# A change to a kernel

A Trainium2 kernel in Tile for eight cores. Each change is traced through the code before it is run; then its result is given, and at the end why.

## The inputs

From the reference program:

~~~python
D_MODEL = 1024
BATCH = 1
SEQ = 2048
DEPTH = 1
RET_WIDTH = D_MODEL // 2
RET_HEADS = 4
RET_HEAD_DIM = RET_WIDTH // RET_HEADS
CONV_WIDTH = D_MODEL - RET_WIDTH
CONV_GROUPS = 8
CONV_K = 3
MIX_WIDTH = RET_WIDTH + CONV_WIDTH
IN_COLS = 4 * RET_WIDTH + 3 * CONV_WIDTH
CHUNK = 128
ROPE_BASE = 10000.0
N_GROUPS = 8
EXPERTS_PER_GROUP = 8
N_EXPERTS = N_GROUPS * EXPERTS_PER_GROUP
TOP_K = 2
EXPERT_FF = D_MODEL // 2
MOE_BLOCK = 128
EPS = 1e-6
kernel_name = "hybrid_retention_shortconv_hiermoe"
_drawn_inputs = setup_float32
def setup_float32(seed: int = 0) -> dict:
    key = jax.random.key(0)
    ks = jax.random.split(key, 16)
    f32 = jnp.float32
    nrm = lambda k, shape, scale: jax.random.normal(k, shape, f32) * scale
    return {
        "x": nrm(ks[0], (BATCH, SEQ, D_MODEL), 1.0),
        "norm1_w": 1.0 + nrm(ks[1], (DEPTH, D_MODEL), 0.02),
        "w_in": nrm(ks[2], (DEPTH, D_MODEL, IN_COLS), D_MODEL ** -0.5),
        "ret_gn_w": 1.0 + nrm(ks[3], (DEPTH, RET_WIDTH), 0.02),
        "conv_w": nrm(ks[4], (DEPTH, CONV_K, CONV_WIDTH), CONV_K ** -0.5),
        "w_o": nrm(ks[5], (DEPTH, MIX_WIDTH, D_MODEL), MIX_WIDTH ** -0.5),
        "norm2_w": 1.0 + nrm(ks[6], (DEPTH, D_MODEL), 0.02),
        "router_g_w": nrm(ks[7], (DEPTH, D_MODEL, N_GROUPS), D_MODEL ** -0.5),
        "router_g_b": nrm(ks[8], (DEPTH, N_GROUPS), 0.01),
        "router_e_w": nrm(ks[9], (DEPTH, N_GROUPS, D_MODEL, EXPERTS_PER_GROUP), D_MODEL ** -0.5),
        "router_e_b": nrm(ks[10], (DEPTH, N_GROUPS, EXPERTS_PER_GROUP), 0.01),
        "w_gate": nrm(ks[11], (DEPTH, N_EXPERTS, D_MODEL, EXPERT_FF), D_MODEL ** -0.5),
        "w_up": nrm(ks[12], (DEPTH, N_EXPERTS, D_MODEL, EXPERT_FF), D_MODEL ** -0.5),
        "w_down": nrm(ks[13], (DEPTH, N_EXPERTS, EXPERT_FF, D_MODEL), EXPERT_FF ** -0.5),
        "final_norm_w": 1.0 + nrm(ks[14], (D_MODEL,), 0.02),
    }
def setup_float32(seed=0):
    import zlib
    import numpy as np
    out = dict(_drawn_inputs(seed))
    spreads = {}
    factors = {'ret_gn_w': 4.712,
     'norm2_w': 3.067,
     'router_g_b': 5.147,
     'router_e_b': 5.905,
     'final_norm_w': 2.873}
    for name, (base, spread) in spreads.items():
        noise = np.random.default_rng([zlib.crc32(name.encode()), seed]).standard_normal(out[name].shape)
        drawn = base * np.exp(spread * noise) if base else spread * noise
        out[name] = __import__('jax').numpy.asarray(drawn.astype(out[name].dtype))
    for name, factor in factors.items():
        out[name] = (out[name] * factor).astype(out[name].dtype)
    return out
def setup_inputs():
    return {k: jnp.asarray(v).astype(jnp.bfloat16) for k, v in setup_float32(0).items()}
~~~

## The kernel

This version passes the check below.

~~~python
import numpy as np
import concourse.bass as bass
import concourse.tile as tile
from concourse import mybir
from concourse.replica_groups import get_cc_xor_peer_info
F32 = mybir.dt.float32
BF16 = mybir.dt.bfloat16
F16 = mybir.dt.float16
I32 = mybir.dt.int32
U32 = mybir.dt.uint32
ALU = mybir.AluOpType
ACT = mybir.ActivationFunctionType
AX = mybir.AxisListType
GROUPS = [list(range(8))]
P = 128
D = 1024
EPS = 1e-6
PC = 64
RING1 = 10
RING2 = 6
NSLOT = 8 * PC
def input_shard_spec():
    ax = ("core_a", "core_b", "hbm")
    return {
        "w_gate": (None, ax, None, None),
        "w_up": (None, ax, None, None),
        "w_down": (None, ax, None, None),
    }
def _tables():
    f = np.float32
    half = 64
    inv = (f(10000.0) ** (-np.arange(half, dtype=f) / f(half))).astype(f)
    ang = np.arange(2048, dtype=f)[:, None] * inv[None, :]
    cos, sin = np.cos(ang.astype(np.float64)), np.sin(ang.astype(np.float64))
    rope = np.concatenate([cos, cos, -sin, sin], axis=1).astype(f)
    lg = np.log1p(-(2.0 ** (-5.0 - np.arange(4))))
    i = np.arange(P)
    qdec = np.exp(lg[None, :] * (i[:, None] + 1)) * (P ** -0.5)
    kdec = np.exp(-lg[None, :] * (i[:, None] + 1))
    ident = np.eye(P)
    tri = (i[None, :] >= i[:, None]).astype(f)
    tris = (i[None, :] > i[:, None]).astype(f)
    rowid = i[:, None] + P * np.arange(5)[None, :] + 1
    io8 = np.tile(np.arange(8)[None, :], (P, 1))
    cst = np.concatenate([ident, tri, qdec, kdec, rowid, io8, io8 + 1], axis=1).astype(f)
    cstb = np.concatenate([ident, tris], axis=1).astype(mybir.dt.np(BF16))
    csth = np.tile(np.arange(NSLOT)[None, :], (P, 1)).astype(np.float16)
    coef = np.zeros((8, 33))
    for r in range(8):
        for j in range(r):
            coef[r, j * 4:(j + 1) * 4] = np.exp(lg * 256 * (r - 1 - j))
        coef[r, 32] = 0.0 if r == 0 else 1.0
    coef = np.ascontiguousarray(np.tile(coef[:, None, :], (1, P, 1))).astype(f)
    cd = np.exp(lg * P)
    return rope, cst, cstb, csth, coef, cd
def kernel(tc, ins, outs):
    nc = tc.nc
    out = outs[0]
    rope_np, cst_np, cstb_np, csth_np, coef_np, cd = _tables()
    rope_d = nc.inline_tensor(rope_np, name="rope_tab")
    cst_d = nc.inline_tensor(cst_np, name="cst_tab")
    cstb_d = nc.inline_tensor(cstb_np, name="cstb_tab")
    csth_d = nc.inline_tensor(csth_np, name="csth_tab")
    coef_d = nc.inline_tensor(coef_np, name="coef_tab")
    send_d = nc.dram_tensor("moe_send", [NSLOT, D], BF16)
    recv_d = nc.dram_tensor("moe_recv", [NSLOT, D], BF16)
    acc_d = nc.dram_tensor("moe_acc", [NSLOT + P, D], BF16)
    back_d = nc.dram_tensor("moe_back", [NSLOT, D], BF16)
    x, w_in, w_o = ins["x"], ins["w_in"], ins["w_o"]
    wg_d, wu_d, wd_d = ins["w_gate"], ins["w_up"], ins["w_down"]
    pid = nc.partition_id()
    V, S, G, T = nc.vector, nc.scalar, nc.gpsimd, nc.tensor
    cpool = tc.sbuf_pool(name="const", bufs=1)
    cp = cpool.__enter__()
    wpool = tc.sbuf_pool(name="ring1", bufs=RING1)
    wp = wpool.__enter__()
    mpool = tc.sbuf_pool(name="mix", bufs=1)
    mp = mpool.__enter__()
    SYNC = mybir.DependencyInfo(mybir.DependencyClass.Sync, mybir.DependencyReason.DATA)
    ring = [wp]
    wdma = []
    def wload(view, chain=0):
        w = ring[0].tile([P, 4096], BF16, name="wt", tag="w")
        kk = view.shape[1]
        wv = w[:].rearrange("p (k n) -> p k n", k=kk)
        h = kk // 2
        for i in range(2):
            d = nc.sync.dma_start(out=wv[:, i * h:(i + 1) * h, :], in_=view[:, i * h:(i + 1) * h, :])
            if chain:
                tc.add_manual_dep(d.ins, wdma[-chain].ins.name, SYNC, reason="paced weight loads")
            wdma.append(d)
        return wv
    w_in_v = w_in[0].rearrange("(k p) n -> p k n", p=P)
    w_o_v = w_o[0].rearrange("(k p) n -> p k n", p=P)
    def load_win(j):
        return wload(w_in_v[:, :, j * 512:(j + 1) * 512])
    vecs = cp.tile([28, P], BF16, name="vecs")
    cstb = cp.tile([P, 256], BF16, name="cstb")
    nc.sync.dma_start(out=cstb[:], in_=cstb_d[:, :])
    nc.scalar.dma_start(out=vecs[0:8, :], in_=ins["norm1_w"][0, :].rearrange("(k p) -> k p", p=P))
    nc.scalar.dma_start(out=vecs[8:16, :], in_=ins["norm2_w"][0, :].rearrange("(k p) -> k p", p=P))
    nc.scalar.dma_start(out=vecs[16:28, :], in_=ins["conv_w"][0].rearrange("j (k p) -> (j k) p", p=P))
    x_sb = cp.tile([P, 2, D], BF16, name="x_sb")
    for t in range(2):
        nc.sync.dma_start(out=x_sb[:, t, :], in_=x[0, bass.ds(pid * 256 + t * P, P), :])
    xh = mp.tile([2, D], BF16, name="xh")
    nc.scalar.dma_start(out=xh[:], in_=x[0, bass.ds((pid * 256 + 2046) % 2048, 2), :])
    w_k = load_win(1)
    cst = cp.tile([P, cst_np.shape[1]], F32, name="cst")
    nc.scalar.dma_start(out=cst[:], in_=cst_d[:, :])
    coef = cp.tile([P, 33], F32, name="coef")
    nc.scalar.dma_start(out=coef[:], in_=coef_d[bass.ds(pid, 1), :, :].rearrange("a p c -> (a p) c"))
    rope = mp.tile([P, 2, 256], F32, name="rope")
    nc.scalar.dma_start(out=rope[:], in_=rope_d[bass.ds(pid * 256, 256), :].rearrange("(t p) d -> p t d", p=P))
    w_v = load_win(2)
    w_q = load_win(0)
    w_g = load_win(3)
    w_gc = load_win(5)
    w_u = load_win(6)
    w_gb = load_win(4)
    ident = cst[:, 0:128]
    tri = cst[:, 128:256]
    qdec = cst[:, 256:260]
    kdec = cst[:, 260:264]
    rowid = cst[:, 264:268]
    holeid = cst[:, 268:269]
    io8 = cst[:, 269:277]
    io8p1 = cst[:, 277:285]
    ident_b = cstb[:, 0:128]
    tris_b = cstb[:, 128:256]
    ones_b = cp.tile([P, P], BF16, name="ones_b")
    V.memset(ones_b[:], 1.0)
    mhalf = cp.tile([P, 8], F32, name="mhalf")
    G.memset(mhalf[:], -0.5)
    def late_loads():
        gnw = mp.tile([P, 512], BF16, name="gnw")
        nc.scalar.dma_start(out=gnw[:], in_=ins["ret_gn_w"][0, :].partition_broadcast(P))
        fnw = cp.tile([P, D], BF16, name="fnw")
        nc.scalar.dma_start(out=fnw[:], in_=ins["final_norm_w"][:].partition_broadcast(P))
        rbias = cp.tile([P, 72], BF16, name="rbias")
        nc.scalar.dma_start(out=rbias[:, 0:8], in_=ins["router_g_b"][0, :].partition_broadcast(P))
        nc.scalar.dma_start(out=rbias[:, 8:72], in_=ins["router_e_b"][0].rearrange("g e -> (g e)").partition_broadcast(P))
        rw_b = mp.tile([P, 8, 72], BF16, name="rw_b")
        nc.gpsimd.dma_start(out=rw_b[:, :, 0:8], in_=ins["router_g_w"][0].rearrange("(k p) g -> p k g", p=P))
        for g in range(8):
            nc.gpsimd.dma_start(out=rw_b[:, :, 8 + 8 * g:16 + 8 * g],
                                in_=ins["router_e_w"][0, g].rearrange("(k p) e -> p k e", p=P))
        csth = cp.tile([P, NSLOT], F16, name="csth")
        nc.scalar.dma_start(out=csth[:], in_=csth_d[:, :])
        zero = mp.tile([P, D], BF16, name="zero")
        G.memset(zero[:], 0.0)
        for c in range(5):
            if c < 4:
                nc.gpsimd.dma_start(out=send_d[c * P:(c + 1) * P, :], in_=zero[:])
            nc.gpsimd.dma_start(out=acc_d[c * P:(c + 1) * P, :], in_=zero[:])
        return gnw, fnw, rbias, rw_b, csth
    pA = tc.psum_pool(name="pA", bufs=2)
    psA = pA.__enter__()
    pB = tc.psum_pool(name="pB", bufs=2)
    psB = pB.__enter__()
    pC = tc.psum_pool(name="pC", bufs=2)
    psC = pC.__enter__()
    pMp = tc.psum_pool(name="pM", bufs=1)
    pM = pMp.__enter__()
    def rsqrt(o, i, n, np_=P):
        G.tensor_tensor(out=o, in0=i, in1=mhalf[0:np_, 0:n], op=ALU.pow)
    vps = psA.tile([P, 28], BF16, name="vps", tag="A")
    T.transpose(out=vps[:], in_=vecs[:], identity=ident_b[0:28, 0:28])
    vT = cp.tile([P, 28], F32, name="vT")
    V.tensor_copy(out=vT[:], in_=vps[:])
    xhi = mp.tile([P, 8, 258], BF16, name="xhi", tag="xhi")
    xlo = mp.tile([P, 8, 258], BF16, name="xlo", tag="xlo")
    for k in range(8):
        tp = (psA if k % 2 == 0 else psB).tile([P, 258], BF16, name="tp", tag="A" if k % 2 == 0 else "B")
        T.transpose(out=tp[:, 2:130], in_=x_sb[:, 0, k * P:(k + 1) * P], identity=ident_b)
        T.transpose(out=tp[:, 130:258], in_=x_sb[:, 1, k * P:(k + 1) * P], identity=ident_b)
        T.transpose(out=tp[:, 0:2], in_=xh[:, k * P:(k + 1) * P], identity=ident_b[0:2, 0:2])
        last_xhi = S.activation(out=xhi[:, k, :], in_=tp[:], func=ACT.Copy, scale=vT[:, k:k + 1])
        V.scalar_tensor_tensor(out=xlo[:, k, :], in0=tp[:], scalar=vT[:, k:k + 1], in1=xhi[:, k, :],
                               op0=ALU.mult, op1=ALU.subtract)
    rstd = cp.tile([P, 2], F32, name="rstd")
    rstdh = mp.tile([2, 1], F32, name="rstdh")
    junk = mp.tile([P, D], BF16, name="junk")
    ss = mp.tile([P, 3], F32, name="ss")
    with tc.issue_after(last_xhi.ins):
        for t in range(2):
            S.activation(out=junk[:], in_=x_sb[:, t, :], func=ACT.Square, accum_out=ss[:, t:t + 1])
        S.activation(out=junk[0:2, :], in_=xh[:], func=ACT.Square, accum_out=ss[0:2, 2:3])
    V.tensor_scalar(out=ss[:, 0:2], in0=ss[:, 0:2], scalar1=1.0 / D, scalar2=EPS, op0=ALU.mult, op1=ALU.add)
    V.tensor_scalar(out=ss[0:2, 2:3], in0=ss[0:2, 2:3], scalar1=1.0 / D, scalar2=EPS, op0=ALU.mult, op1=ALU.add)
    rsqrt(rstd[:], ss[:, 0:2], 2)
    rsqrt(rstdh[:], ss[0:2, 2:3], 1, 2)
    V.tensor_tensor(out=rstdh[:], in0=rstdh[:], in1=coef[0:2, 32:33], op=ALU.mult)
    def proj_tok(w, t):
        ps = psA.tile([P, 512], F32, name="pj", tag="A")
        for k in range(8):
            for s, src in enumerate((xhi, xlo)):
                T.matmul(out=ps[:], lhsT=src[:, k, 2 + t * P:2 + (t + 1) * P], rhs=w[:, k, :],
                         start=(k == 0 and s == 0), stop=(k == 7 and s == 1))
        return ps
    sk = mp.tile([P, 2, 4], F32, name="sk")
    sq = mp.tile([P, 2, 4], F32, name="sq")
    for t in range(2):
        V.tensor_scalar(out=sk[:, t, :], in0=kdec, scalar1=rstd[:, t:t + 1], scalar2=None, op0=ALU.mult)
        V.tensor_scalar(out=sq[:, t, :], in0=qdec, scalar1=rstd[:, t:t + 1], scalar2=None, op0=ALU.mult)
    rp = tc.sbuf_pool(name="ropet", bufs=1)
    rpp = rp.__enter__()
    order = {}
    def rope_evac(ps, sc, t, name):
        r = mp.tile([P, 4, P], F32, name=name, tag=name)
        a = rpp.tile([P, 4, P], F32, name="ra", tag="ra")
        V.tensor_tensor(out=a[:], in0=ps[:].rearrange("p (h d) -> p h d", h=4),
                        in1=sc[:, t, :].unsqueeze(2).to_broadcast([P, 4, P]), op=ALU.mult)
        b = rpp.tile([P, 4, P], F32, name="rb", tag="rb")
        V.tensor_tensor(out=b[:], in0=a[:], in1=rope[:, t, 0:128].unsqueeze(1).to_broadcast([P, 4, P]), op=ALU.mult)
        c = rpp.tile([P, 4, P], F32, name="rc", tag="rc")
        G.tensor_tensor(out=c[:, :, 0:64], in0=a[:, :, 64:128],
                        in1=rope[:, t, 128:192].unsqueeze(1).to_broadcast([P, 4, 64]), op=ALU.mult)
        order["pool"] = G.tensor_tensor(out=c[:, :, 64:128], in0=a[:, :, 0:64],
                        in1=rope[:, t, 192:256].unsqueeze(1).to_broadcast([P, 4, 64]), op=ALU.mult)
        order["dve"] = V.tensor_tensor(out=r[:], in0=b[:], in1=c[:], op=ALU.add)
        return r
    kr = [rope_evac(proj_tok(w_k, t), sk, t, f"kr{t}") for t in range(2)]
    with tc.issue_after(order["pool"].ins):
        gnw, fnw, rbias, rw_b, csth = late_loads()
    vv = []
    for t in range(2):
        ps = proj_tok(w_v, t)
        v_t = mp.tile([P, 4, P], F32, name=f"v{t}")
        S.activation(out=v_t[:], in_=ps[:].rearrange("p (h d) -> p h d", h=4), func=ACT.Copy, scale=rstd[:, t:t + 1])
        vv.append(v_t)
    kvA = mp.tile([P, 4, P], F32, name="kvA")
    Tst = mp.tile([P, 4, P], F32, name="Tst")
    for t in range(2):
        ps = psB.tile([P, 4, P], F32, name="kvps", tag="B")
        for h in range(4):
            T.matmul(out=ps[:, h, :], lhsT=kr[t][:, h, :], rhs=vv[t][:, h, :], start=(h == 0), stop=(h == 3),
                     skip_group_check=True)
        if t == 0:
            for h in range(4):
                S.activation(out=kvA[:, h, :], in_=ps[:, h, :], func=ACT.Copy, scale=float(cd[h]))
        else:
            for h in range(4):
                V.tensor_tensor(out=Tst[:, h, :], in0=ps[:, h, :], in1=kvA[:, h, :], op=ALU.add)
                S.activation(out=Tst[:, h, :], in_=Tst[:, h, :], func=ACT.Copy, scale=float(cd[h]))
    strecv = mp.tile([P, 8, 512], F32, name="strecv")
    with tc.collective(replica_groups=GROUPS, shared_outs=[strecv[:]], sems=1) as cc:
        inc = cc.remote_dma_broadcast_einops(strecv[:], Tst[:].rearrange("p h d -> p (h d)"),
                                             remote_sem=cc.sems[0], repeat="R p f -> S p R f")
        cc.wait_inc(cc.sems[0], inc, acquire=[strecv[:]])
    qr = [rope_evac(proj_tok(w_q, t), sq, t, f"qr{t}") for t in range(2)]
    kT, qT, AT = [], [], []
    for t in range(2):
        for nm, srcs, lst in (("kT", kr, kT), ("qT", qr, qT)):
            ps = psB.tile([P, 4, P], F32, name="tr", tag="B")
            for h in range(4):
                T.transpose(out=ps[:, h, :], in_=srcs[t][:, h, :], identity=ident)
            o = mp.tile([P, 4, P], F32, name=f"{nm}{t}")
            S.activation(out=o[:], in_=ps[:], func=ACT.Copy)
            lst.append(o)
    for t in range(2):
        ps = psB.tile([P, 4, P], F32, name="sc", tag="B")
        for h in range(4):
            T.matmul(out=ps[:, h, :], lhsT=kT[t][:, h, :], rhs=qT[t][:, h, :], start=(h == 0), stop=(h == 3),
                     skip_group_check=True)
        a = mp.tile([P, 4, P], F32, name=f"AT{t}", tag=f"kr{t}")
        V.tensor_tensor(out=a[:], in0=ps[:], in1=tri.unsqueeze(1).to_broadcast([P, 4, P]), op=ALU.mult)
        AT.append(a)
    gs = []
    for t in range(2):
        ps = proj_tok(w_g, t)
        g_t = mp.tile([P, 512], F32, name=f"g{t}")
        S.activation(out=g_t[:], in_=ps[:], func=ACT.Silu, scale=rstd[:, t:t + 1])
        G.tensor_tensor(out=g_t[:], in0=g_t[:], in1=gnw[:], op=ALU.mult)
        gs.append(g_t)
    wo = [wload(w_o_v[:, :, n * 512:(n + 1) * 512]) for n in range(2)]
    ew = {}
    def load_part(i, chain=0):
        e, part = divmod(i, 3)
        src = (wg_d, wu_d, wd_d)[part][0, e].rearrange("(k p) n -> p k n", p=P)
        ew[(e, part)] = wload(src, chain)
    for i in range(RING1):
        load_part(i)
    rb = mp.tile([P, 258], F32, name="rb")
    rbp = psB.tile([P, 258], F32, name="rbp", tag="B")
    rcol = mp.tile([P, P], F32, name="rcol")
    for t in range(2):
        V.tensor_copy(out=rcol[:], in_=rstd[:, t:t + 1].to_broadcast([P, P]))
        T.matmul(out=rbp[:, 2 + t * P:2 + (t + 1) * P], lhsT=rcol[:], rhs=ident, start=True, stop=True)
    rcolh = mp.tile([2, P], F32, name="rcolh")
    V.tensor_copy(out=rcolh[:], in_=rstdh[:].to_broadcast([2, P]))
    T.matmul(out=rbp[:, 0:2], lhsT=rcolh[:], rhs=ident[0:2, 0:2], start=True, stop=True)
    V.tensor_copy(out=rb[:], in_=rbp[:])
    rb2 = mp.tile([P, 258], F32, name="rb2")
    G.tensor_tensor(out=rb2[:], in0=rb[:], in1=rb[:], op=ALU.mult)
    mhi = mp.tile([P, 8, 256], BF16, name="mhi")
    mlo = mp.tile([P, 8, 256], BF16, name="mlo")
    cvp = tc.sbuf_pool(name="convt", bufs=2)
    cvt = cvp.__enter__()
    def proj_ch(w, m):
        ps = psA.tile([P, 258], F32, name="pc", tag="A")
        for k in range(8):
            for s, src in enumerate((xhi, xlo)):
                T.matmul(out=ps[:], lhsT=w[:, k, m * P:(m + 1) * P], rhs=src[:, k, :],
                         start=(k == 0 and s == 0), stop=(k == 7 and s == 1))
        return ps
    for m in range(4):
        gcp = proj_ch(w_gc, m)
        a = cvt.tile([P, 258], F32, name="cva", tag="cva")
        V.tensor_tensor(out=a[:], in0=gcp[:], in1=rb2[:], op=ALU.mult)
        up = proj_ch(w_u, m)
        c1 = cvt.tile([P, 258], F32, name="cvc", tag="cvc")
        V.tensor_tensor(out=c1[:], in0=up[:], in1=a[:], op=ALU.mult)
        b = cvt.tile([P, 256], F32, name="cvb", tag="cvb")
        V.tensor_scalar(out=b[:], in0=c1[:, 0:256], scalar1=vT[:, 16 + m:17 + m], scalar2=None, op0=ALU.mult)
        V.scalar_tensor_tensor(out=b[:], in0=c1[:, 1:257], scalar=vT[:, 20 + m:21 + m], in1=b[:], op0=ALU.mult, op1=ALU.add)
        V.scalar_tensor_tensor(out=b[:], in0=c1[:, 2:258], scalar=vT[:, 24 + m:25 + m], in1=b[:], op0=ALU.mult, op1=ALU.add)
        gbp = proj_ch(w_gb, m)
        gbr = cvt.tile([P, 256], F32, name="gbr", tag="gbr")
        V.tensor_tensor(out=gbr[:], in0=gbp[:, 2:258], in1=rb[:, 2:258], op=ALU.mult)
        G.tensor_tensor(out=b[:], in0=b[:], in1=gbr[:], op=ALU.mult)
        S.activation(out=mhi[:, 4 + m, :], in_=b[:], func=ACT.Copy)
        G.tensor_tensor(out=mlo[:, 4 + m, :], in0=b[:], in1=mhi[:, 4 + m, :], op=ALU.subtract)
    tmp = strecv
    for j in range(8):
        G.tensor_tensor(out=tmp[:, j, :].rearrange("p (h d) -> p h d", h=4),
                        in0=strecv[:, j, :].rearrange("p (h d) -> p h d", h=4),
                        in1=coef[:, 4 * j:4 * j + 4].unsqueeze(2).to_broadcast([P, 4, P]), op=ALU.mult)
    for st in (4, 2, 1):
        V.tensor_tensor(out=tmp[:, 0:st, :], in0=tmp[:, 0:st, :], in1=tmp[:, st:2 * st, :], op=ALU.add)
    prev = [tmp[:, 0, :].rearrange("p (h d) -> p h d", h=4)]
    prB = mp.tile([P, 4, P], F32, name="prB")
    for h in range(4):
        V.scalar_tensor_tensor(out=prB[:, h, :], in0=tmp[:, 0, h * P:(h + 1) * P], scalar=float(cd[h]), in1=kvA[:, h, :],
                               op0=ALU.mult, op1=ALU.add)
    prev.append(prB[:])
    for t in range(2):
        ps = psB.tile([P, 4, P], F32, name="ops", tag="B")
        for h in range(4):
            T.matmul(out=ps[:, h, :], lhsT=AT[t][:, h, :], rhs=vv[t][:, h, :], start=(h == 0), stop=False,
                     skip_group_check=True)
        for h in range(4):
            T.matmul(out=ps[:, h, :], lhsT=qT[t][:, h, :], rhs=prev[t][:, h, :], start=False, stop=(h == 3),
                     skip_group_check=True)
        st = mp.tile([P, 4, 6], F32, name=f"bst{t}")
        mv = mp.tile([P, 4, 2], F32, name=f"bmv{t}")
        for h in range(4):
            V.bn_stats(out=st[:, h, :], in_=ps[:, h, :])
        for h in range(4):
            V.bn_aggr(out=mv[:, h, :], in_=st[:, h, :])
        ve = mp.tile([P, 4], F32, name=f"bve{t}")
        V.tensor_scalar(out=ve[:], in0=mv[:, :, 1], scalar1=EPS, scalar2=None, op0=ALU.add)
        rsqrt(ve[:], ve[:], 4)
        on = mp.tile([P, 4, P], F32, name=f"on{t}", tag=f"qr{t}")
        for h in range(4):
            V.tensor_scalar(out=on[:, h, :], in0=ps[:, h, :], scalar1=mv[:, h, 0:1], scalar2=ve[:, h:h + 1],
                            op0=ALU.subtract, op1=ALU.mult)
        G.tensor_tensor(out=on[:], in0=on[:], in1=gs[t][:].rearrange("p (h d) -> p h d", h=4), op=ALU.mult)
        ps2 = psB.tile([P, 4, P], F32, name="rT", tag="B")
        for h in range(4):
            T.transpose(out=ps2[:, h, :], in_=on[:, h, :], identity=ident)
        S.activation(out=mhi[:, 0:4, t * P:(t + 1) * P], in_=ps2[:], func=ACT.Copy)
        V.tensor_tensor(out=mlo[:, 0:4, t * P:(t + 1) * P], in0=ps2[:], in1=mhi[:, 0:4, t * P:(t + 1) * P], op=ALU.subtract)
    Rw = mp.tile([P, 8, 72], F32, name="Rw")
    with tc.issue_after(order["dve"].ins):
        V.tensor_tensor(out=Rw[:], in0=rw_b[:], in1=vT[:, 8:16].unsqueeze(2).to_broadcast([P, 8, 72]), op=ALU.mult)
    x2 = cp.tile([P, 2, D], F32, name="x2")
    goh_b = cp.tile([P, 2, 8], BF16, name="goh_b")
    xm = cp.tile([P, 2, D], BF16, name="xm")
    meta = cp.tile([P, 2, 4], F16, name="meta")
    ss2 = cp.tile([P, 2, 2], F32, name="ss2")
    ssv = cp.tile([P, 2], F32, name="ssv")
    rmT = cp.tile([4, NSLOT], F32, name="rmT")
    mT = cp.tile([4, NSLOT], F32, name="mT")
    mps = pM.tile([4, NSLOT], F32, name="mps", tag="M")
    rstd2 = cp.tile([P, 2], F32, name="rstd2")
    destf = cp.tile([P, 2], F32, name="destf")
    desti = cp.tile([P, 2], I32, name="desti")
    sm = tc.sbuf_pool(name="small", bufs=2)
    smp = sm.__enter__()
    g1f = cp.tile([P, 2], F32, name="g1f")
    for t in range(2):
        for n in range(2):
            ps = psA.tile([P, 512], F32, name="po", tag="A")
            order = [4, 5, 6, 7, 0, 1, 2, 3]
            for i, k in enumerate(order):
                for s, src in enumerate((mhi, mlo)):
                    T.matmul(out=ps[:], lhsT=src[:, k, t * P:(t + 1) * P], rhs=wo[n][:, k, :],
                             start=(i == 0 and s == 0), stop=(i == 7 and s == 1))
            V.tensor_tensor(out=x2[:, t, n * 512:(n + 1) * 512], in0=ps[:], in1=x_sb[:, t, n * 512:(n + 1) * 512], op=ALU.add)
            S.activation(out=junk[:, 0:512], in_=x2[:, t, n * 512:(n + 1) * 512], func=ACT.Square, accum_out=ss2[:, t, n:n + 1])
        V.tensor_tensor(out=ssv[:, t:t + 1], in0=ss2[:, t, 0:1], in1=ss2[:, t, 1:2], op=ALU.add)
        V.tensor_scalar(out=ssv[:, t:t + 1], in0=ssv[:, t:t + 1], scalar1=1.0 / D, scalar2=EPS, op0=ALU.mult, op1=ALU.add)
        rsqrt(rstd2[:, t:t + 1], ssv[:, t:t + 1], 1)
        x2T = mp.tile([P, 8, P], F32, name=f"x2T{t}", tag=("xhi", "xlo")[t])
        for n in range(2):
            ps = psB.tile([P, 4, P], F32, name="xT", tag="B")
            for k in range(4):
                T.transpose(out=ps[:, k, :], in_=x2[:, t, (4 * n + k) * P:(4 * n + k + 1) * P], identity=ident)
            if n == 0:
                V.tensor_copy(out=x2T[:, 0:4, :], in_=ps[:])
            else:
                S.activation(out=x2T[:, 4:8, :], in_=ps[:], func=ACT.Copy)
        lps = psC.tile([P, 72], F32, name="lps", tag="C")
        for k in range(8):
            T.matmul(out=lps[:], lhsT=x2T[:, k, :], rhs=Rw[:, k, :], start=(k == 0), stop=(k == 7))
        lg = smp.tile([P, 72], F32, name="lg", tag="lg")
        V.scalar_tensor_tensor(out=lg[:], in0=lps[:], scalar=rstd2[:, t:t + 1], in1=rbias[:], op0=ALU.mult, op1=ALU.add)
        gm = smp.tile([P, 8], F32, name="gm", tag="gm")
        gi = smp.tile([P, 8], U32, name="gi", tag="gi")
        V.max(out=gm[:], in_=lg[:, 0:8])
        V.max_index(out=gi[:], in_max=gm[:], in_values=lg[:, 0:8])
        ng = smp.tile([P, 1], F32, name="ng", tag="ng")
        V.tensor_scalar(out=ng[:], in0=gm[:, 0:1], scalar1=-1.0, scalar2=None, op0=ALU.mult)
        gex = smp.tile([P, 8], F32, name="gex", tag="gex")
        gsum = smp.tile([P, 1], F32, name="gsum", tag="gsum")
        S.activation(out=gex[:], in_=lg[:, 0:8], func=ACT.Exp, bias=ng[:], accum_out=gsum[:])
        V.tensor_copy(out=g1f[:, t:t + 1], in_=gi[:, 0:1])
        V.tensor_scalar(out=goh_b[:, t, :], in0=io8, scalar1=g1f[:, t:t + 1], scalar2=None, op0=ALU.is_equal)
        S.activation(out=xm[:, t, :], in_=x2[:, t, :], func=ACT.Copy, scale=rstd2[:, t:t + 1])
        pps = psC.tile([P, 8], F32, name="pps", tag="C")
        T.matmul(out=pps[:], lhsT=tris_b, rhs=goh_b[:, t, :], start=True, stop=(t == 0))
        if t == 1:
            T.matmul(out=pps[:], lhsT=ones_b[:], rhs=goh_b[:, 0, :], start=False, stop=True)
        pen = smp.tile([P, 8], F32, name="pen", tag="pen")
        V.tensor_scalar(out=pen[:], in0=goh_b[:, t, :], scalar1=1.0, scalar2=1e30, op0=ALU.subtract, op1=ALU.mult)
        em = smp.tile([P, 8, 8], F32, name="em", tag="em")
        V.tensor_tensor(out=em[:], in0=lg[:, 8:72].rearrange("p (g e) -> p g e", g=8),
                        in1=pen[:].unsqueeze(2).to_broadcast([P, 8, 8]), op=ALU.add)
        pj = smp.tile([P, 8], F32, name="pj8", tag="pj8")
        V.tensor_tensor(out=pj[:], in0=pps[:], in1=goh_b[:, t, :], op=ALU.mult)
        pos = smp.tile([P, 1], F32, name="pos", tag="pos")
        V.tensor_reduce(out=pos[:], in_=pj[:], axis=AX.X, op=ALU.add)
        ov = smp.tile([P, 1], F32, name="ov", tag="ov")
        V.tensor_scalar(out=ov[:], in0=pos[:], scalar1=float(PC), scalar2=65536.0, op0=ALU.is_ge, op1=ALU.mult)
        V.scalar_tensor_tensor(out=destf[:, t:t + 1], in0=g1f[:, t:t + 1], scalar=float(PC), in1=pos[:], op0=ALU.mult, op1=ALU.add)
        V.tensor_tensor(out=destf[:, t:t + 1], in0=destf[:, t:t + 1], in1=ov[:], op=ALU.add)
        V.tensor_copy(out=desti[:, t:t + 1], in_=destf[:, t:t + 1])
        G.indirect_dma_start(out=send_d[:, :], out_offset=bass.IndirectOffsetOnAxis(ap=desti[:, t:t + 1], axis=0),
                             in_=xm[:, t, :], in_offset=None, bounds_check=NSLOT - 1, oob_is_err=False)
        emx = smp.tile([P, 8], F32, name="emx", tag="emx")
        ei = smp.tile([P, 8], U32, name="ei", tag="ei")
        emf = em[:].rearrange("p g e -> p (g e)")
        V.max(out=emx[:], in_=emf)
        V.max_index(out=ei[:], in_max=emx[:], in_values=emf)
        dd = smp.tile([P, 1], F32, name="dd", tag="dd")
        V.tensor_tensor(out=dd[:], in0=emx[:, 1:2], in1=emx[:, 0:1], op=ALU.subtract)
        ee = smp.tile([P, 1], F32, name="ee", tag="ee")
        S.activation(out=ee[:], in_=dd[:], func=ACT.Exp)
        Sel = smp.tile([P, NSLOT], F16, name="Sel", tag="Sel")
        V.tensor_scalar(out=Sel[:], in0=csth[:], scalar1=destf[:, t:t + 1], scalar2=None, op0=ALU.is_equal)
        ef = smp.tile([P, 2], F32, name="ef", tag="ef")
        V.tensor_copy(out=ef[:], in_=ei[:, 0:2])
        g8 = smp.tile([P, 1], F32, name="g8", tag="g8")
        V.tensor_scalar(out=g8[:], in0=g1f[:, t:t + 1], scalar1=8.0, scalar2=-1.0, op0=ALU.mult, op1=ALU.add)
        V.tensor_scalar(out=meta[:, t, 0:2], in0=ef[:], scalar1=g8[:], scalar2=None, op0=ALU.subtract)
        den = smp.tile([P, 1], F32, name="den", tag="den")
        V.tensor_scalar(out=den[:], in0=ee[:], scalar1=1.0, scalar2=gsum[:], op0=ALU.add, op1=ALU.mult)
        gt = smp.tile([P, 1], F32, name="gt", tag="gt")
        V.reciprocal(out=gt[:], in_=den[:])
        V.tensor_copy(out=meta[:, t, 2:3], in_=gt[:])
        V.tensor_tensor(out=meta[:, t, 3:4], in0=gt[:], in1=ee[:], op=ALU.mult)
        T.matmul(out=mps[:], lhsT=meta[:, t, :], rhs=Sel[:], start=(t == 0), stop=(t == 1))
    V.tensor_copy(out=mT[:], in_=mps[:])
    with tc.collective(replica_groups=GROUPS, shared_outs=[recv_d[:, :], rmT[:]], sems=2) as cc:
        inc0 = cc.remote_dma_broadcast_einops(rmT[:].rearrange("p (s c) -> p s c", s=8), mT[:].rearrange("p (s c) -> p s c", s=8),
                                              remote_sem=cc.sems[0], rearrange="R p S c -> S p R c")
        inc1 = cc.remote_dma_broadcast_einops(recv_d[:, :].flatten(), send_d[:, :].flatten(), remote_sem=cc.sems[1],
                                              rearrange="R (S c) -> S (R c)")
        cc.wait_inc(cc.sems[0], inc0, acquire=[rmT[:]])
        cc.wait_inc(cc.sems[1], inc1, acquire=[recv_d[:, :]])
    sm.__exit__(None, None, None)
    cvp.__exit__(None, None, None)
    rp.__exit__(None, None, None)
    mpool.__exit__(None, None, None)
    qpool = tc.sbuf_pool(name="moe", bufs=1)
    qp = qpool.__enter__()
    xpool = tc.sbuf_pool(name="moex", bufs=3)
    xp = xpool.__enter__()
    wpool2 = tc.sbuf_pool(name="ring2", bufs=RING2)
    ring[0] = wpool2.__enter__()
    for i in range(RING1, RING1 + RING2):
        load_part(i, 1 if i < RING1 + 3 else 3)
    tps = psC.tile([P, 4, 4], F32, name="tps", tag="C")
    for c in range(4):
        T.transpose(out=tps[:, c, :], in_=rmT[:, c * P:(c + 1) * P], identity=ident[0:4, 0:4])
    rmf = qp.tile([P, 4, 4], F32, name="rmf")
    V.tensor_copy(out=rmf[:], in_=tps[:])
    oh = qp.tile([P, 4, 2, 8], F32, name="oh")
    V.tensor_tensor(out=oh[:], in0=rmf[:, :, 0:2].unsqueeze(3).to_broadcast([P, 4, 2, 8]),
                    in1=io8p1.unsqueeze(1).unsqueeze(1).to_broadcast([P, 4, 2, 8]), op=ALU.is_equal)
    mm = qp.tile([P, 4, 8], BF16, name="mm")
    V.tensor_tensor(out=mm[:], in0=oh[:, :, 0, :], in1=oh[:, :, 1, :], op=ALU.add)
    sps = psC.tile([P, 4, 8], F32, name="sps", tag="C")
    T.matmul(out=sps[:], lhsT=tris_b, rhs=mm[:], start=True, stop=False, skip_group_check=True)
    for c in range(3):
        T.matmul(out=sps[:, c + 1:4, :], lhsT=ones_b[:], rhs=mm[:, c:c + 1, :].to_broadcast([P, 3 - c, 8]), start=False,
                 stop=(c == 2), skip_group_check=True)
    Bm = qp.tile([P, 4, 2, 2, 8], F16, name="Bm")
    G.tensor_tensor(out=Bm[:, :, :, 0, :], in0=oh[:], in1=rowid.unsqueeze(2).unsqueeze(2).to_broadcast([P, 4, 2, 8]), op=ALU.mult)
    G.tensor_tensor(out=Bm[:, :, :, 1, :], in0=oh[:], in1=rmf[:, :, 2:4].unsqueeze(3).to_broadcast([P, 4, 2, 8]), op=ALU.mult)
    posk = qp.tile([P, 4, 2], F32, name="posk")
    pt = qp.tile([P, 4, 2, 8], F32, name="pt")
    V.tensor_tensor(out=pt[:], in0=oh[:], in1=sps[:].unsqueeze(2).to_broadcast([P, 4, 2, 8]), op=ALU.mult)
    V.tensor_reduce(out=posk[:], in_=pt[:], axis=AX.X, op=ALU.add)
    lps2 = psC.tile([P, 2, 8], F32, name="lps2", tag="C")
    n = 0
    for c in range(4):
        for k in range(2):
            A = xp.tile([P, P], F16, name="A", tag="A")
            V.tensor_scalar(out=A[:], in0=csth[:, 0:P], scalar1=posk[:, c, k:k + 1], scalar2=None, op0=ALU.is_equal)
            T.matmul(out=lps2[:], lhsT=A[:], rhs=Bm[:, c, k, :, :], start=(n == 0), stop=(n == 7))
            n += 1
    gidx = qp.tile([P, 8], I32, name="gidx")
    V.tensor_scalar(out=gidx[:], in0=lps2[:, 0, :], scalar1=-1.0, scalar2=0.0, op0=ALU.add, op1=ALU.max)
    lst = qp.tile([P, 2, 8], F32, name="lst")
    V.tensor_copy(out=lst[:], in_=lps2[:])
    sidx = qp.tile([P, 8], I32, name="sidx")
    sfx = qp.tile([P, 8], F32, name="sfx")
    V.tensor_scalar(out=sfx[:], in0=lst[:, 0, :], scalar1=0.0, scalar2=holeid, op0=ALU.is_equal, op1=ALU.mult)
    V.scalar_tensor_tensor(out=sidx[:], in0=lst[:, 0, :], scalar=-1.0, in1=sfx[:], op0=ALU.add, op1=ALU.add)
    def gather(e):
        xg = xp.tile([P, D], BF16, name="xg", tag="xg")
        G.indirect_dma_start(out=xg[:], out_offset=None, in_=recv_d[:, :],
                             in_offset=bass.IndirectOffsetOnAxis(ap=gidx[:, e:e + 1], axis=0))
        return xg
    def expert_in(xg):
        tp = psC.tile([P, 8, P], BF16, name="xgt", tag="C")
        for k in range(8):
            T.transpose(out=tp[:, k, :], in_=xg[:, k * P:(k + 1) * P], identity=ident_b)
        hT = xp.tile([P, 8, P], BF16, name="hT", tag="hT")
        V.tensor_tensor(out=hT[:], in0=tp[:], in1=vT[:, 8:16].unsqueeze(2).to_broadcast([P, 8, P]), op=ALU.mult)
        return hT
    xgs = [gather(0), gather(1)]
    hT = expert_in(xgs[0])
    for e in range(8):
        wg, wu, wd = ew[(e, 0)], ew[(e, 1)], ew[(e, 2)]
        if e + 2 < 8:
            xgs.append(gather(e + 2))
        gp = psA.tile([P, 4, P], F32, name="gp", tag="A")
        up = psB.tile([P, 4, P], F32, name="up", tag="B")
        for ps, w in ((gp, wg), (up, wu)):
            for f in range(4):
                for k in range(8):
                    T.matmul(out=ps[:, f, :], lhsT=w[:, k, f * P:(f + 1) * P], rhs=hT[:, k, :],
                             start=(k == 0), stop=(k == 7))
        if e + 1 < 8:
            hT = expert_in(xgs[e + 1])
        sg = xp.tile([P, 4, P], F32, name="sg", tag="sg")
        S.activation(out=sg[:], in_=gp[:], func=ACT.Silu)
        aT = xp.tile([P, 4, P], BF16, name="aT", tag="aT")
        V.tensor_tensor(out=aT[:], in0=up[:], in1=sg[:], op=ALU.mult)
        yv = xp.tile([P, D], BF16, name="yv", tag="yv")
        for n in range(2):
            yp = (psA if n == 0 else psB).tile([P, 512], F32, name="yp", tag="A" if n == 0 else "B")
            for f in range(4):
                T.matmul(out=yp[:], lhsT=aT[:, f, :], rhs=wd[:, f, n * 512:(n + 1) * 512], start=(f == 0), stop=(f == 3))
            if n == 0:
                S.activation(out=yv[:, 0:512], in_=yp[:], func=ACT.Copy, scale=lst[:, 1, e:e + 1])
            else:
                V.tensor_scalar(out=yv[:, 512:1024], in0=yp[:], scalar1=lst[:, 1, e:e + 1], scalar2=None, op0=ALU.mult)
        G.indirect_dma_start(out=acc_d[:, :], out_offset=bass.IndirectOffsetOnAxis(ap=sidx[:, e:e + 1], axis=0),
                             in_=yv[:], in_offset=None, bounds_check=NSLOT + P - 1, oob_is_err=True, compute_op=ALU.add)
        if e == 0:
            ring[0] = wp
            for i in range(RING1 + RING2, 24):
                load_part(i, 3)
    with tc.collective(replica_groups=GROUPS, shared_outs=[back_d[:, :]], sems=1) as cc:
        inc = cc.remote_dma_broadcast_einops(back_d[:, :].flatten(), acc_d[0:NSLOT, :].flatten(), remote_sem=cc.sems[0],
                                             rearrange="R (S c) -> S (R c)")
        cc.wait_inc(cc.sems[0], inc, acquire=[back_d[:, :]])
    wpool2.__exit__(None, None, None)
    fpool = tc.sbuf_pool(name="fin", bufs=1)
    fp = fpool.__enter__()
    fin = qp.tile([P, 2, D], BF16, name="fin")
    frec = [fp.tile([P, 8, D], BF16, name=f"frec{t}") for t in range(2)]
    ov_ = out[0].rearrange("(r t p) f -> t p r f", t=2, p=P)
    for t in range(2):
        yt = qp.tile([P, D], BF16, name=f"yt{t}")
        G.indirect_dma_start(out=yt[:], out_offset=None, in_=back_d[:, :],
                             in_offset=bass.IndirectOffsetOnAxis(ap=desti[:, t:t + 1], axis=0))
        V.tensor_tensor(out=x2[:, t, :], in0=x2[:, t, :], in1=yt[:], op=ALU.add)
        ss3 = qp.tile([P, 1], F32, name=f"ss3{t}")
        jk = qp.tile([P, D], BF16, name=f"jk{t}")
        S.activation(out=jk[:], in_=x2[:, t, :], func=ACT.Square, accum_out=ss3[:])
        V.tensor_scalar(out=ss3[:], in0=ss3[:], scalar1=1.0 / D, scalar2=EPS, op0=ALU.mult, op1=ALU.add)
        rsqrt(ss3[:], ss3[:], 1)
        V.scalar_tensor_tensor(out=fin[:, t, :], in0=x2[:, t, :], scalar=ss3[:], in1=fnw[:], op0=ALU.mult, op1=ALU.mult)
    with tc.collective(replica_groups=GROUPS, shared_outs=[frec[0][:], frec[1][:]], sems=2) as cc:
        cc.wait_entry_barrier(synchronizes=[frec[0][:], frec[1][:]])
        for arm in tc.SwitchCoreId([mybir.EngineType.Pool, mybir.EngineType.SP, mybir.EngineType.Activation]):
            rank = arm.logical % 8
            peers = [get_cc_xor_peer_info(arm.logical - rank + r, r, node_id_4=arm.node_id_4) for r in range(8)]
            me = peers[rank]
            for t in range(2):
                cc.remote_dma(frec[t][:, rank, :], fin[:, t, :], remote_sem=cc.sems[t], pid=me.peer_pid,
                              routing_id=me.peer_routing_id, dma_engine_mask=me.peer_dma_mask)
            if rank == 0:
                total = sum(p.peer_dma_mask.bit_count() for p in peers)
                for t in range(2):
                    cc.wait_inc(cc.sems[t], total, acquire=[frec[t][:]])
                for t in range(2):
                    for h in range(2):
                        (nc.sync if h == 0 else nc.scalar).dma_start(
                            out=ov_[t, :, 4 * h:4 * h + 4, :], in_=frec[t][:, 4 * h:4 * h + 4, :])
    for pool in (fpool, xpool, qpool, wpool, pMp, pC, pB, pA, cpool):
        pool.__exit__(None, None, None)
~~~

## The check

Each version is built for the chip and then run in the instruction-level simulator with its race detector on. The run must end, and the outputs must be finite and agree with the reference within bounds. A version can fail by a data race, a semaphore race, a deadlock, NaN or inf, wrong values, a read of memory that it has not written, or a refusal by the build. The simulator fills memory that was never written with NaN and refuses most reads of bytes that still belong to an earlier tile. Tile gives a tile its slot at its first write; tiles of one tag take their slots in the order in which the code first writes them, while other ready work may be reordered; a deadlock over slots is found when the kernel is built.

## Change 1, to the kernel above

~~~diff
--- before.py
+++ after.py
@@ -132,34 +132,31 @@
     V.memset(ones_b[:], 1.0)
     mhalf = cp.tile([P, 8], F32, name="mhalf")
     G.memset(mhalf[:], -0.5)
+    zero = mp.tile([P, D], BF16, name="zero")
+    G.memset(zero[:], 0.0)
+    gnw = mp.tile([P, 512], BF16, name="gnw")
+    nc.sync.dma_start(out=gnw[:], in_=ins["ret_gn_w"][0, :].partition_broadcast(P))
+    rw_b = mp.tile([P, 8, 72], BF16, name="rw_b")
+    nc.sync.dma_start(out=rw_b[:, :, 0:8], in_=ins["router_g_w"][0].rearrange("(k p) g -> p k g", p=P))
+    for g in range(8):
+        nc.sync.dma_start(out=rw_b[:, :, 8 + 8 * g:16 + 8 * g],
+                          in_=ins["router_e_w"][0, g].rearrange("(k p) e -> p k e", p=P))
+    rbias = cp.tile([P, 72], BF16, name="rbias")
+    nc.sync.dma_start(out=rbias[:, 0:8], in_=ins["router_g_b"][0, :].partition_broadcast(P))
+    nc.sync.dma_start(out=rbias[:, 8:72], in_=ins["router_e_b"][0].rearrange("g e -> (g e)").partition_broadcast(P))
+    csth = cp.tile([P, NSLOT], F16, name="csth")
+    nc.sync.dma_start(out=csth[:], in_=csth_d[:, :])
+    fnw = cp.tile([P, D], BF16, name="fnw")
     def late_loads():
-        gnw = mp.tile([P, 512], BF16, name="gnw")
-        nc.scalar.dma_start(out=gnw[:], in_=ins["ret_gn_w"][0, :].partition_broadcast(P))
-        fnw = cp.tile([P, D], BF16, name="fnw")
-        nc.scalar.dma_start(out=fnw[:], in_=ins["final_norm_w"][:].partition_broadcast(P))
-        rbias = cp.tile([P, 72], BF16, name="rbias")
-        nc.scalar.dma_start(out=rbias[:, 0:8], in_=ins["router_g_b"][0, :].partition_broadcast(P))
-        nc.scalar.dma_start(out=rbias[:, 8:72], in_=ins["router_e_b"][0].rearrange("g e -> (g e)").partition_broadcast(P))
-        rw_b = mp.tile([P, 8, 72], BF16, name="rw_b")
-        nc.gpsimd.dma_start(out=rw_b[:, :, 0:8], in_=ins["router_g_w"][0].rearrange("(k p) g -> p k g", p=P))
-        for g in range(8):
-            nc.gpsimd.dma_start(out=rw_b[:, :, 8 + 8 * g:16 + 8 * g],
-                                in_=ins["router_e_w"][0, g].rearrange("(k p) e -> p k e", p=P))
-        csth = cp.tile([P, NSLOT], F16, name="csth")
-        nc.scalar.dma_start(out=csth[:], in_=csth_d[:, :])
-        zero = mp.tile([P, D], BF16, name="zero")
-        G.memset(zero[:], 0.0)
-        for c in range(5):
-            if c < 4:
-                nc.gpsimd.dma_start(out=send_d[c * P:(c + 1) * P, :], in_=zero[:])
-            nc.gpsimd.dma_start(out=acc_d[c * P:(c + 1) * P, :], in_=zero[:])
-        return gnw, fnw, rbias, rw_b, csth
+        nc.sync.dma_start(out=send_d[:, :].rearrange("(c p) d -> p c d", p=P), in_=zero[:].unsqueeze(1).to_broadcast([P, 4, D]))
+        nc.sync.dma_start(out=acc_d[:, :].rearrange("(c p) d -> p c d", p=P), in_=zero[:].unsqueeze(1).to_broadcast([P, 5, D]))
+        nc.sync.dma_start(out=fnw[:], in_=ins["final_norm_w"][:].partition_broadcast(P))
+    pC = tc.psum_pool(name="pC", bufs=2)
+    psC = pC.__enter__()
     pA = tc.psum_pool(name="pA", bufs=2)
     psA = pA.__enter__()
     pB = tc.psum_pool(name="pB", bufs=2)
     psB = pB.__enter__()
-    pC = tc.psum_pool(name="pC", bufs=2)
-    psC = pC.__enter__()
     pMp = tc.psum_pool(name="pM", bufs=1)
     pM = pMp.__enter__()
     def rsqrt(o, i, n, np_=P):
@@ -221,8 +218,6 @@
         order["dve"] = V.tensor_tensor(out=r[:], in0=b[:], in1=c[:], op=ALU.add)
         return r
     kr = [rope_evac(proj_tok(w_k, t), sk, t, f"kr{t}") for t in range(2)]
-    with tc.issue_after(order["pool"].ins):
-        gnw, fnw, rbias, rw_b, csth = late_loads()
     vv = []
     for t in range(2):
         ps = proj_tok(w_v, t)
@@ -281,6 +276,8 @@
         ew[(e, part)] = wload(src, chain)
     for i in range(RING1):
         load_part(i)
+        if i == 1:
+            late_loads()
     rb = mp.tile([P, 258], F32, name="rb")
     rbp = psB.tile([P, 258], F32, name="rbp", tag="B")
     rcol = mp.tile([P, P], F32, name="rcol")
@@ -481,6 +478,17 @@
     ring[0] = wpool2.__enter__()
     for i in range(RING1, RING1 + RING2):
         load_part(i, 1 if i < RING1 + 3 else 3)
+    for pool in (pMp, pB, pA):
+        pool.__exit__(None, None, None)
+    pG = tc.psum_pool(name="pG", bufs=1)
+    psG = pG.__enter__()
+    pY = tc.psum_pool(name="pY", bufs=2)
+    psY = pY.__enter__()
+    gps = [psG.tile([P, 4, P], F32, name=f"gp{i}") for i in range(2)]
+    ups = [psG.tile([P, 4, P], F32, name=f"up{i}") for i in range(2)]
+    for i in range(2):
+        V.memset(gps[i][:], 0.0)
+        V.memset(ups[i][:], 0.0)
     tps = psC.tile([P, 4, 4], F32, name="tps", tag="C")
     for c in range(4):
         T.transpose(out=tps[:, c, :], in_=rmT[:, c * P:(c + 1) * P], identity=ident[0:4, 0:4])
@@ -496,6 +504,13 @@
     for c in range(3):
         T.matmul(out=sps[:, c + 1:4, :], lhsT=ones_b[:], rhs=mm[:, c:c + 1, :].to_broadcast([P, 3 - c, 8]), start=False,
                  stop=(c == 2), skip_group_check=True)
+    cps = psC.tile([1, 8], F32, name="cps", tag="C")
+    for c in range(4):
+        T.matmul(out=cps[:], lhsT=ones_b[:, 0:1], rhs=mm[:, c, :], start=(c == 0), stop=(c == 3))
+    cnt = qp.tile([1, 8], I32, name="cnt")
+    V.tensor_scalar(out=cnt[:], in0=cps[:], scalar1=1.0, scalar2=128.0, op0=ALU.max, op1=ALU.min)
+    _, cvals = nc.values_load_multi_w_load_instructions(cnt[0:1, 0:8], engines=(mybir.EngineType.PE,), min_val=1, max_val=P)
+    moves = [nc.tensor.move_shape([nc.tensor.shape_register(e)], [[(1, cvals[e])]]) for e in range(8)]
     Bm = qp.tile([P, 4, 2, 2, 8], F16, name="Bm")
     G.tensor_tensor(out=Bm[:, :, :, 0, :], in0=oh[:], in1=rowid.unsqueeze(2).unsqueeze(2).to_broadcast([P, 4, 2, 8]), op=ALU.mult)
     G.tensor_tensor(out=Bm[:, :, :, 1, :], in0=oh[:], in1=rmf[:, :, 2:4].unsqueeze(3).to_broadcast([P, 4, 2, 8]), op=ALU.mult)
@@ -537,13 +552,14 @@
         wg, wu, wd = ew[(e, 0)], ew[(e, 1)], ew[(e, 2)]
         if e + 2 < 8:
             xgs.append(gather(e + 2))
-        gp = psA.tile([P, 4, P], F32, name="gp", tag="A")
-        up = psB.tile([P, 4, P], F32, name="up", tag="B")
-        for ps, w in ((gp, wg), (up, wu)):
-            for f in range(4):
-                for k in range(8):
-                    T.matmul(out=ps[:, f, :], lhsT=w[:, k, f * P:(f + 1) * P], rhs=hT[:, k, :],
-                             start=(k == 0), stop=(k == 7))
+        gp, up = gps[e % 2], ups[e % 2]
+        sr = nc.tensor.shape_register(e)
+        with tc.issue_after(moves[e].ins):
+            for ps, w in ((gp, wg), (up, wu)):
+                for f in range(4):
+                    for k in range(8):
+                        T.matmul(out=ps[:, f, :].shape_from_register(sr), lhsT=w[:, k, f * P:(f + 1) * P],
+                                 rhs=hT[:, k, :].shape_from_register(sr), start=(k == 0), stop=(k == 7))
         if e + 1 < 8:
             hT = expert_in(xgs[e + 1])
         sg = xp.tile([P, 4, P], F32, name="sg", tag="sg")
@@ -552,7 +568,7 @@
         V.tensor_tensor(out=aT[:], in0=up[:], in1=sg[:], op=ALU.mult)
         yv = xp.tile([P, D], BF16, name="yv", tag="yv")
         for n in range(2):
-            yp = (psA if n == 0 else psB).tile([P, 512], F32, name="yp", tag="A" if n == 0 else "B")
+            yp = psY.tile([P, 512], F32, name="yp", tag="Y")
             for f in range(4):
                 T.matmul(out=yp[:], lhsT=aT[:, f, :], rhs=wd[:, f, n * 512:(n + 1) * 512], start=(f == 0), stop=(f == 3))
             if n == 0:
@@ -603,5 +619,5 @@
                     for h in range(2):
                         (nc.sync if h == 0 else nc.scalar).dma_start(
                             out=ov_[t, :, 4 * h:4 * h + 4, :], in_=frec[t][:, 4 * h:4 * h + 4, :])
-    for pool in (fpool, xpool, qpool, wpool, pMp, pC, pB, pA, cpool):
+    for pool in (fpool, xpool, qpool, wpool, pY, pG, pC, cpool):
         pool.__exit__(None, None, None)
~~~

### Trace

1. The hunks in order.
 - Setup: `zero`, `gnw`, `rw_b`, `rbias` and `csth` are written at top level, with DMAs on `nc.sync`. `fnw` is named there and written in `late_loads`.
 - `late_loads` now issues one DMA into `send_d`, one into `acc_d`, and the `fnw` load.
 - `pC` opens before `pA` and `pB`.
 - The `tc.issue_after(order["pool"].ins)` block goes, and `late_loads()` runs after `load_part(1)`.
 - Before the expert phase pM, pB and pA close. `pG` (four tiles) and `pY` (two slots) open, and four memsets follow.
 - `cps`, `cnt`, PE value loads and eight `move_shape` instructions are added.
 - Gate and up matmuls take a column count from a shape register; `yp` moves to `psY`; the closing pool list changes.

2. Names and first writes. `gnw` is first read in the `gs` loop, `rbias` and `csth` in the routing loop, `rw_b` in `Rw`, `fnw` in the last norm. Each has its DMA under the same name earlier in program order. `rw_b` columns 0:8 plus eight pieces 8..72 cover all 72. `rbias` gets 0:8 and 8:72. `order["dve"]` is still set by `rope_evac` and is read before `order` becomes a list. Nothing reads an unwritten name.

3. Legality of the moved DMAs. The inputs are bf16 and so are `rw_b`, `gnw`, `rbias` and `fnw`; `csth_d` and `csth` are both fp16. No cast occurs, so SP may issue them: the Trainium skill's DMA page ties only casts and accumulation to GpSimd. The `rw_b` pieces are 128×8 runs of 8 elements, 1024 descriptors over 16 engines, far below 65,535 per engine.

4. Do the zero fills cover the right rows? `send_d` is [512, 1024], viewed with c=4, p=128, and row c·128+p receives `zero[p]`. `acc_d` is [640, 1024] with c=5. The SBUF source repeats its middle dimension with step 0 and keeps partitions in dim 0. Repetition is on the source, which that DMA page allows; each destination element is named once. All rows are zeroed.

5. Does anything order these fills before the scatters? The token scatter writes `send_d[:, :]` and the expert scatter accumulates into `acc_d[:, :]`. Both come later in program order on tensors that Tile tracks, so a semaphore wait joins the SP fill to the Pool scatter. `zero` itself is written by `G.memset` and read by SP, another tracked pair. The removed `issue_after` carried only issue order on one engine, not the data edge. That suspicion closes.

6. Can SP now deadlock? Ring indices: w_k 0, w_v 1, w_q 2, w_g 3, w_gc 4, w_u 5, w_gb 6, `wo` 7 and 8, part 0 at 9. `load_part(1)` takes index 10, slot 0, and waits for the last `w_k` matmul. stands on this: the last `w_k` matmul needs `x_sb`, `xh`, `vecs`, `cstb` and the PSUM evacuation into `xhi` and `xlo`, all issued earlier. The late fills come behind it in code order. `load_part(4)` waits for `w_g`, whose evacuation by Silu needs no late load; the product with `gnw` has `gnw` issued long before. `load_part(9)`, index 18, takes slot 8 and waits for `wo[1]` in the output projection, after the fills. No cycle forms.

7. PSUM count. First phase: pC 2, pA 2, pB 2, pM 1, seven banks. Then pM, pB, pA close in reverse order of opening, leaving pC. `gp0, gp1, up0, up1` have distinct names, as `v{t}` has with one buffer, and each is 4×128×4 = 2048 bytes: four banks. pY adds two. The total is 2+4+2 = 8 banks, exactly the memory. `mps` was read into `mT` before closing, and the memsets in reused banks wait on the old tiles' accessors.

8. Tag C order: `tps` slot 0, `sps` slot 1, `cps` slot 0, `lps2` slot 1. `cps` needs `tps` released by the `rmf` copy, which comes first. `lps2` needs `sps` released by `pt`, which does not depend on `lps2`. The later `xgt` tiles need `cps` read by `cnt` and `lps2` read by `gidx` and `lst`. No slot wait closes on itself.

9. Counts. `lhsT=ones_b[:, 0:1]` is [128,1], rhs `mm[:, c, :]` is [128,8], output [1,8], accumulated over c=0..3. `mm` holds 0 or 1 because the two experts of a token differ, and empty slots carry 0 while `io8p1` begins at 1. The sum is the entry count per expert, clamped to 1..128 and converted to I32. Positions are exclusive prefix sums, so entries occupy 0..count−1 in `lst`. A count of 40 streams columns 0..39, all the live ones. An empty expert streams one column.

10. Are shape registers set before use? PE loads the values after V writes `cnt`, a tracked SBUF read. `moves[e]` uses register e, and expert e's matmuls are traced inside `tc.issue_after(moves[e].ins)`, which puts an edge on the same engine for each. Eight separate registers are used, so no later move overwrites one in use. The Trainium skill does not say how many exist.

11. What is read past the count? `S.activation(out=sg[:], in_=gp[:])` and the `up` product read all 512 columns. For e=0 and e=1 the tail holds the memset's 0.0; for e=2 it holds finite data of expert 0 or zero; e=7 likewise follows 5, 3, 1. The Trainium skill's PSUM page says `first_mm` clears bits, not data, so the tail survives. With f=1 starting after f=0's eight matmuls, clearing the bank's bits loses no open sum.

12. Does the tail leak? Row j of `yp` depends only on column j of `aT`. `lst[j,1,e]` is 0 beyond the count, so `yv` rows are finite times 0. `sidx` sends them to row 512+p through `holeid`, outside the `acc_d[0:NSLOT]` sent back.

13. Reuse races: expert 2 writes `gps[0]` after expert 0's Silu read it, a tracked write after read. Different e%2 tiles sit in different banks. `yp` alternates the two Y slots and waits for ScalarE or VectorE readers. The end closes fpool, xpool, qpool, wpool, pY, pG, pC, cpool, with every open pool named once.

14. Weighing: no certain or possible fault was found. The riskiest access is the full-width read of `gp` and `up` after a partial write, closed by `V.memset(gps[i][:], 0.0)`, `V.memset(ups[i][:], 0.0)` and the zero gate in `lst`. The remaining doubt is the builder's treatment of register-shaped operands. A pass is forecast.

Verdict before the run: it passes the check (chance of passing: 80 in 100).

### Result

The version passed the check.

## Why change 1 passed

A near version read memory that it had not written, or went out of bounds:

~~~text
concourse.bass_interp.WorkerFailure: Worker process crashed during simulation: 1 (exit code 1), 2 (exit code 1), 3 (exit code 1), 4 (exit code 1), 5 (exit code 1), 7 (exit code 1), 8 (exit code 1)
Worker 1 raised RuntimeError: Attempt to read data for psum tensor gp_1386 (id: 61) accessed memory that's potentially conflicting with
- po_1047 (line 381, id: 50)
(The other workers' errors are in this exception's `raised`, and on stderr.)
~~~

From that version to this one:

~~~diff
--- before.py
+++ after.py
@@ -152,10 +152,10 @@
         nc.sync.dma_start(out=acc_d[:, :].rearrange("(c p) d -> p c d", p=P), in_=zero[:].unsqueeze(1).to_broadcast([P, 5, D]))
         nc.sync.dma_start(out=fnw[:], in_=ins["final_norm_w"][:].partition_broadcast(P))
+    pC = tc.psum_pool(name="pC", bufs=2)
+    psC = pC.__enter__()
     pA = tc.psum_pool(name="pA", bufs=2)
     psA = pA.__enter__()
     pB = tc.psum_pool(name="pB", bufs=2)
     psB = pB.__enter__()
-    pC = tc.psum_pool(name="pC", bufs=2)
-    psC = pC.__enter__()
     pMp = tc.psum_pool(name="pM", bufs=1)
     pM = pMp.__enter__()
@@ -479,4 +479,15 @@
     for i in range(RING1, RING1 + RING2):
         load_part(i, 1 if i < RING1 + 3 else 3)
+    for pool in (pMp, pB, pA):
+        pool.__exit__(None, None, None)
+    pG = tc.psum_pool(name="pG", bufs=1)
+    psG = pG.__enter__()
+    pY = tc.psum_pool(name="pY", bufs=2)
+    psY = pY.__enter__()
+    gps = [psG.tile([P, 4, P], F32, name=f"gp{i}") for i in range(2)]
+    ups = [psG.tile([P, 4, P], F32, name=f"up{i}") for i in range(2)]
+    for i in range(2):
+        V.memset(gps[i][:], 0.0)
+        V.memset(ups[i][:], 0.0)
     tps = psC.tile([P, 4, 4], F32, name="tps", tag="C")
     for c in range(4):
@@ -542,6 +553,5 @@
         if e + 2 < 8:
             xgs.append(gather(e + 2))
-        gp = psA.tile([P, 4, P], F32, name="gp", tag="A")
-        up = psB.tile([P, 4, P], F32, name="up", tag="B")
+        gp, up = gps[e % 2], ups[e % 2]
         sr = nc.tensor.shape_register(e)
         with tc.issue_after(moves[e].ins):
@@ -559,5 +569,5 @@
         yv = xp.tile([P, D], BF16, name="yv", tag="yv")
         for n in range(2):
-            yp = (psA if n == 0 else psB).tile([P, 512], F32, name="yp", tag="A" if n == 0 else "B")
+            yp = psY.tile([P, 512], F32, name="yp", tag="Y")
             for f in range(4):
                 T.matmul(out=yp[:], lhsT=aT[:, f, :], rhs=wd[:, f, n * 512:(n + 1) * 512], start=(f == 0), stop=(f == 3))
@@ -610,4 +620,4 @@
                         (nc.sync if h == 0 else nc.scalar).dma_start(
                             out=ov_[t, :, 4 * h:4 * h + 4, :], in_=frec[t][:, 4 * h:4 * h + 4, :])
-    for pool in (fpool, xpool, qpool, wpool, pMp, pC, pB, pA, cpool):
+    for pool in (fpool, xpool, qpool, wpool, pY, pG, pC, cpool):
         pool.__exit__(None, None, None)
~~~

The new matmuls write only the first `cvals[e]` columns of each 128-column block, through `ps[:, f, :].shape_from_register(sr)`. Yet `S.activation(out=sg[:], in_=gp[:], func=ACT.Silu)` and the product with `up` read all 512 columns. So the columns past the count need defined bytes that belong to the same tile.

The passing version supplies them with `V.memset(gps[i][:], 0.0)` and `V.memset(ups[i][:], 0.0)`, on four tiles allocated once and reused through `gp, up = gps[e % 2], ups[e % 2]`. Later tails then hold zeros or an earlier expert's finite values. In `lst[:, 1, e:e + 1]` the rows past the count are 0, and `holeid` sends them to `acc_d` rows from 512 on, which are not sent back.

The near version took a fresh `gp` from `psA.tile(..., tag="A")`, with no full write. Its message says a read of `gp_1386` hit bytes still held by `po_1047`, the output-projection tile of the same tag: the unwritten tail. The rule, that most reads of bytes still owned by an earlier tile are refused, is the stated check, and the message shows one such read.

Four banks for pG, two for pY and two for pC fill the 8 banks, which is why pM, pB and pA close first.

The trace in hindsight. The forecast was right, and step 11 with step 12 decided it: partial write, full read, memset, zero gate. Step 11 spoke of the values in the tail; the message shows that ownership of the bytes is checked as well, and the same memset settles that.

Step 6 holds on a recount: part 0 is index 9, so `load_part(4)` is index 13, slot 3, which `w_g` held.

The result settles the doubts left open in step 10 (number of shape registers) and step 14 (register-shaped operands) for the build and simulator; a chip run is not run.

To carry over. When a matmul's column count becomes a runtime value, find every full-width read of its PSUM tile and check that the same tile had a full write first, and that the stale columns are finite and gated out.
